# A change to a kernel

A Trainium2 kernel in raw Bass. Each change is traced through the code before it is run; then its result is given, and at the end why.

## The inputs

From the reference program:

~~~python
D_MODEL = 1024
BATCH = 1
SEQ = 256
DEPTH = 2
GRID_W = 64
CTX_LEN = 256
N_EVEN = (DEPTH + 1) // 2
N_ODD = DEPTH // 2
N_MOD = 6
FNET_GROUPS = 4
FNET_GROUP_DIM = 128
FNET_WIDTH = FNET_GROUPS * FNET_GROUP_DIM
NA_HEADS = 8
NA_HEAD_DIM = 64
NA_WIDTH = NA_HEADS * NA_HEAD_DIM
NA_KH_MAX = 8
NA_KW = 16
EVEN_IN_WIDTH = FNET_WIDTH + 3 * NA_WIDTH
EVEN_MIX_WIDTH = FNET_WIDTH + NA_WIDTH
GQA_Q_HEADS = 12
GQA_KV_HEADS = 3
GQA_HEAD_DIM = 64
GQA_Q_WIDTH = GQA_Q_HEADS * GQA_HEAD_DIM
GQA_KV_WIDTH = GQA_KV_HEADS * GQA_HEAD_DIM
Q_BLOCK = 128
ROPE_THETA = 10000.0
S5_GROUPS = 16
S5_GROUP_DIM = 16
S5_WIDTH = S5_GROUPS * S5_GROUP_DIM
S5_STATE = 64
S5_DT_MIN = 0.001
S5_DT_MAX = 0.1
ODD_IN_WIDTH = GQA_Q_WIDTH + 2 * GQA_KV_WIDTH + S5_WIDTH
ODD_MIX_WIDTH = GQA_Q_WIDTH + S5_WIDTH
D_FF_DENSE = 2816
N_EXPERTS = 8
TOP_K = 2
D_FF_EXPERT = 3584
EPS = 1e-6
NEG_INF = -1e30
kernel_name = 'hybrid_fourier_natten_gqa_s5_moe_dit'
~~~

The reference program's inputs, by name, type and shape:

~~~text
x: float32 [1, 256, 1024]
c: float32 [1, 1024]
ctx: float32 [1, 256, 1024]
c_ctx: float32 [1024]
ev_mod_w: float32 [1, 1024, 6144]
ev_mod_b: float32 [1, 6144]
ev_norm_mix: float32 [1, 1024]
ev_norm_ffn: float32 [1, 1024]
ev_w_in: float32 [1, 1024, 2048]
ev_q_gain: float32 [1, 64]
ev_k_gain: float32 [1, 64]
ev_rpb: float32 [1, 8, 15, 31]
ev_w_out: float32 [1, 1024, 1024]
ev_ffn_w1: float32 [1, 1024, 2816]
ev_ffn_w3: float32 [1, 1024, 2816]
ev_ffn_w2: float32 [1, 2816, 1024]
od_mod_w: float32 [1, 1024, 6144]
od_mod_b: float32 [1, 6144]
od_norm_mix: float32 [1, 1024]
od_norm_ffn: float32 [1, 1024]
od_w_in: float32 [1, 1024, 1408]
od_q_gain: float32 [1, 64]
od_k_gain: float32 [1, 64]
od_s5_a_re: float32 [1, 2, 16, 64]
od_s5_a_im: float32 [1, 2, 16, 64]
od_s5_log_step: float32 [1, 2, 16]
od_s5_b_re: float32 [1, 2, 16, 64, 16]
od_s5_b_im: float32 [1, 2, 16, 64, 16]
od_s5_c_re: float32 [1, 2, 16, 16, 64]
od_s5_c_im: float32 [1, 2, 16, 16, 64]
od_s5_d: float32 [1, 256]
od_s5_glu_w: float32 [1, 256, 256]
od_s5_glu_b: float32 [1, 256]
od_w_out: float32 [1, 1024, 1024]
od_router_w: float32 [1, 1024, 8]
od_router_b: float32 [1, 8]
od_exp_w1: float32 [1, 8, 1024, 3584]
od_exp_w3: float32 [1, 8, 1024, 3584]
od_exp_w2: float32 [1, 8, 3584, 1024]
~~~

## The kernel

This version passes the check below. Parts that the changes do not touch are left out, as marked.

~~~python
from contextlib import ExitStack
import numpy as np
import concourse.bass as bass
from concourse import mybir
F32 = mybir.dt.float32
F32R = mybir.dt.float32r
I32 = mybir.dt.int32
ALU = mybir.AluOpType
ACT = mybir.ActivationFunctionType
AX = mybir.AxisListType.X
P = 128
D = 1024
DC = D // P
SEQ = CTX = 256
GRID_W = 64
LAT_TILES, TILES = SEQ // P, (SEQ + CTX) // P
TOK = SEQ + CTX
HD = 64
# ... lines 19 to 22 left out
PAIRS = S5_GROUPS // 2
UNITS = 2 * PAIRS
FF = 2816
FC = FF // P
NE, FE = 8, 3584
# ... lines 28 to 52 left out
C_ID, C_REV, C_TRI, C_ONE, C_IOTA, C_MASK, C_COS, C_SIN = 0, 128, 256, 384, 512, 640, 704, 832
C_SEL, C_E16, C_ALL = 960, 962, 978
V_NORM, V_MODB, V_ARE, V_AIM, V_STEP, V_D, V_GLUB = 0, 32, 128, 144, 160, 176, 178
V_HEAD, V_RB, V_RW, V_ALL = 180, 436, 444, 508
# ... lines 57 to 59 left out
CHUNK, TAU = 8, 9
# ... lines 61 to 65 left out
def constants():
# ... lines 67 to 75 left out
    c[:, C_MASK:C_MASK + GRID_W] = np.where((k >= start) & (k < start + NA_KW), 0.0, -1e30)
# ... lines 77 to 96 left out
def build(nc, a, out):
    ctx = ExitStack()
    with ctx:
        def sb(name, shape, dt=F32):
            return ctx.enter_context(nc.sbuf_tensor(name, shape, dt))
        def sem(name):
            return ctx.enter_context(nc.semaphore(name))
        bank = [ctx.enter_context(nc.psum_tensor(f"bank{i}", [P, 512], F32)) for i in range(8)]
# ... lines 105 to 112 left out
        X = sb("X", [P, TILES, D])
        with ExitStack() as mixing:
            def mix(name, shape, dt=F32):
                return mixing.enter_context(nc.sbuf_tensor(name, shape, dt))
            S = mix("S", [P, 6656])
            HT = mix("HT", [P, 4096])
            B = mix("B", [P, FC * TOK])
        with ExitStack() as dense:
            def ffn(name, shape, dt=F32):
                return dense.enter_context(nc.sbuf_tensor(name, shape, dt))
            GF = ffn("GF", [P, 2, D])
# ... lines 124 to 127 left out
        with ExitStack() as moe:
            def exp(name, shape, dt=F32):
                return moe.enter_context(nc.sbuf_tensor(name, shape, dt))
# ... lines 131 to 140 stand in the diff
        mod = [sb(f"mod{i}", [P, 48, 2]) for i in range(2)]
        coef = sb("coef", [P, 4, DC, 2])
        ss = sb("ss", [P, TILES])
# ... lines 144 to 146 left out
        warm = sb("warm", [P, 1])
        rsum = sb("rsum", [P, 4])
        rinv = sb("rinv", [P, 4])
# ... lines 150 to 155 stand in the diff
        xn = B[:, 0:TILES * D].rearrange("p (t d) -> p t d", t=TILES)
        hn = B[:, 0:4 * TOK * 4].rearrange("p (n t c) -> p n t c", n=4, t=TILES)
        oT = B[:, 2048:2048 + DC * TOK].rearrange("p (c t) -> p c t", c=DC)
        G = S[:, 0:2 * D].rearrange("p (s d) -> p s d", s=2)
# ... lines 160 to 166 left out
        bias_raw = B[:, 8192:9216].rearrange("p (b n) -> p b n", b=2)
        prob = S[:, 1024:2560].rearrange("p (b n) -> p b n", b=3)
        pT = S[:, 2560:4608].rearrange("p (b h n) -> p b h n", b=2, h=2)
        s5v = sb("s5v", [P, 32, UNITS])
        flag = sb("flag", [P, 1], I32)
        qn = B[:, 0:1536].rearrange("p (t c) -> p t c", t=2)
        kn = B[:, 1536:3072].rearrange("p (t h b d) -> p t h b d", t=TILES, h=KVH, b=2)
        vn = B[:, 3072:3840].rearrange("p (t c) -> p t c", t=TILES)
        un = B[:, 3840:4864].rearrange("p (t c) -> p t c", t=TILES)
        oTo = B[:, 4864:6912].rearrange("p (c t) -> p c t", c=DC)
        gluw = B[:, 1536:2048].rearrange("p (k n) -> p k n", k=2)
# ... lines 178 to 188 left out
        prod = [S[:, 0:1152], B[:, 9216:10368]]
        rot0 = [B[:, 9216 + 1024 * c:10240 + 1024 * c].rearrange("p (u a) -> p u a", u=UNITS) for c in range(2)]
# ... lines 191 to 194 left out
        W_E = B[:, 6912:11008].rearrange("p (u c s) -> p u c s", u=UNITS, c=2)
        U = X[:, 2:4, :].rearrange("p b n -> p (b n)")[0:SEQ // 4, :].rearrange("p (b n) -> p b n", b=CHUNK)
        U2 = B[0:SEQ // 4, 4864:6912].rearrange("p (g m) -> p g m", g=S5_GROUPS)
# ... lines 198 to 211 left out
        def w_o(u, c, m, rows_):
            at = 576 * (u // 2) + 288 * c + 144 * (u % 2) + 16 * m
            return W_O[rows_, at:at + CHUNK * S5_DIM]
# ... lines 215 to 225 stand in the diff
        cond_landed, vec_landed, cst_landed, x_landed, dft_landed = (
            sem("cond_landed"), sem("vec_landed"), sem("cst_landed"), sem("x_landed"), sem("dft_landed"))
        dve_step, act_step, pool_step = sem("dve_step"), sem("act_step"), sem("pool_step")
        cond_ready, mod_psum, mod_row, mod_turned, mod_ready = (
            sem("cond_ready"), sem("mod_psum"), sem("mod_row"), sem("mod_turned"), sem("mod_ready"))
        coef_ready, square_sum, xn_ready, xn_turned, ht_act, ht_dve = (
            sem("coef_ready"), sem("square_sum"), sem("xn_ready"), sem("xn_turned"), sem("ht_act"), sem("ht_dve"))
        in_psum, in_copied, in_squared, in_summed, in_normed, head_ready = (
            sem("in_psum"), sem("in_copied"), sem("in_squared"), sem("in_summed"), sem("in_normed"), sem("head_ready"))
        qk_turned, qk_act, qk_dve = sem("qk_turned"), sem("qk_act"), sem("qk_dve")
        four_a, four_t, four_b, four_o = sem("four_a"), sem("four_t"), sem("four_b"), sem("four_o")
        bias_landed = [sem("bias0_landed"), sem("bias1_landed")]
        bias_ready, bias_used = sem("bias_ready"), sem("bias_used")
        scores = [sem("scores0"), sem("scores1")]
        row_max, exp_done, prob_ready, prob_turned, pt_ready, o_psum, o_ready = (
            sem("row_max"), sem("exp_done"), sem("prob_ready"), sem("prob_turned"),
            sem("pt_ready"), sem("o_psum"), sem("o_ready"))
        gate_psum, gate_ready = sem("gate_psum"), sem("gate_ready")
        res_psum, res_gated, res_done = sem("res_psum"), sem("res_gated"), sem("res_done")
        ffn_tail = sem("ffn_tail")
        up_silu, g_full, g_hi, g_lo = sem("up_silu"), sem("g_full"), sem("g_hi"), sem("g_lo")
        ht_hi, ht_lo = sem("ht_hi"), sem("ht_lo")
        mean_ready, root_ready = sem("mean_ready"), sem("root_ready")
        s5_rden, s5_raw = sem("s5_rden"), sem("s5_raw")
        prod_saved, rot_saved = [sem("prod0_saved"), sem("prod1_saved")], sem("rot_saved")
        wo_landed, wet_landed, rot_landed, u_saved, u_landed, lag_saved, t_landed = (
            sem("wo_landed"), sem("wet_landed"), sem("rot_landed"), sem("u_saved"), sem("u_landed"),
            sem("lag_saved"), sem("t_landed"))
        pad_ready, lag_psum, lag_ready, we_turned, we_act, we_dve, u_turned, ut_act, ut_dve = (
            sem("pad_ready"), sem("lag_psum"), sem("lag_ready"), sem("we_turned"), sem("we_act"), sem("we_dve"),
            sem("u_turned"), sem("ut_act"), sem("ut_dve"))
        u_act, u_dve = sem("u_act"), sem("u_dve")
        s5_e, s5_e_used, s5_prev, s5_y, y_turned, y5s_ready = (
            sem("s5_e"), sem("s5_e_used"), sem("s5_prev"), sem("s5_y"), sem("y_turned"), sem("y5s_ready"))
        y5_gelu, glu_landed, glu_psum, glu_sig, ssm_ready = (
            sem("y5_gelu"), sem("glu_landed"), sem("glu_psum"), sem("glu_sig"), sem("ssm_ready"))
        logits, top_gap, top_exp, sel_ready, ranks, flag_ready = (
            sem("logits"), sem("top_gap"), sem("top_exp"), sem("sel_ready"), sem("ranks"), sem("flag_ready"))
        pick_ready, pick_turned, gta_act, gta_dve = (
# ... lines 265 to 270 stand in the diff
        e_scatter, e_added, gte_ready = sem("e_scatter"), sem("e_added"), sem("gte_ready")
        final_ready, halves_reused = sem("final_ready"), sem("halves_reused")
        out_done = sem("out_done")
        block = ctx.enter_context(nc.Block())
# ... lines 275 to 307 left out
        def XN(q, t):
            if q == 1:
                return B[:, 6144 + D * t:6144 + D * (t + 1)]
            if q == 2 and t >= 2:
                return B[:, 8704 + D * (t - 2):8704 + D * (t - 1)]
            return xn[:, t, :]
# ... lines 314 to 330 left out
        (R_L, R_EQ, R_L2, R_C, R_O1, R_O2, R_SEL, R_GATE, R_POS, R_POS2, R_T) = range(11)
        @block.sync
        def _(sp):
# ... lines 334 to 367 left out
            for b in range(CHUNK):
                src = bass.AP(scr_lag.tensor, (CHUNK - 1 - b) * S5_DIM,
# ... lines 370 to 374 left out
            def expert_half(e, n, u, wait):
                h = (2 * S_MOE + u) % HALVES
                if wait:
                    sp.wait_ge(unit_done, F_UNITS + E_UNITS * n + u - HALVES + 1)
                    sp.sem_inc(halves_reused, 1)
# ... lines 380 to 403 left out
        def _(pe):
# ... lines 405 to 540 left out
            def gate_row(q, x):
                layer, m, streams = GATES[q]
                s, half = divmod(x, 2)
                k = 2 * sum(GATES[i][2] for i in range(q)) + x
                if k >= 1:
                    pe.wait_ge(gate_ready, k)
# ... lines 547 to 553 left out
            def w_out(slot0, tiles, oTv, r0, gate):
                for b in range(2 * tiles):
                    t, half = divmod(b, 2)
                    if t == 0:
                        wait_slot(pe, slot0 + half)
# ... lines 559 to 569 left out
            def dense_swiglu(r0):
                for u, what in enumerate(F_ORDER):
# ... lines 572 to 588 left out
                    else:
# ... lines 590 to 592 left out
                        if kh == 0:
                            if d == 0 and q:
                                pe.wait_ge(res_gated, r0 + 8 * q - 4)
                            if d == 0 and q == 0:
                                pe.wait_ge(gate_ready, 8)
# ... lines 598 to 668 left out
            def s5_tables():
# ... lines 670 to 678 left out
                for g in range(S5_GROUPS):
                    if g % 8 == 0:
                        pe.wait_ge(u_act if g == 0 else u_dve, 1)
                    mm = pe.transpose(bank[6 + g // 8][:, 64 * (g % 8):64 * (g % 8) + 64], U2[:, g, :], ident[0:64, 0:64])
# ... lines 683 to 713 left out
            def s5_out(q):
# ... lines 715 to 717 left out
                half = slice(64 * (q % 2), 64 * (q % 2) + 64)
                for x in range(5):
                    for j in range(4):
# ... lines 721 to 724 left out
                        else:
                            d, c = divmod(x - 1, 2)
                            u = PAIRS * d + g // 2
                            mm = pe.matmul(o, Sp[half, c, u, :], w_o(u, c, 1 - d, half), start=False, stop=(x == 4))
                if q == 3:
                    mm.then_inc(s5_y, 1)
            def s5_turn():
                pe.wait_ge(y5_gelu, 1)
                for b in range(CHUNK):
                    for h in range(2):
                        mm = pe.matmul(bank[7][64 * h:64 * h + 64, 64 * b:64 * b + 64],
                                       gel[:, 64 * b:64 * b + 64],
                                       ident.rearrange("p (l h a) -> p l h a", l=2, h=2)[:, :, h, :],
# ... lines 738 to 779 left out
            tri, one = cst[:, C_TRI:C_TRI + P], cst[:, C_ONE:C_ONE + P]
            sel = s5v[:, R_SEL, :]
# ... lines 782 to 785 left out
            mm.then_inc(ranks, 1)
            def gather(e, scatters):
                pe.wait_ge(e_added, scatters)
                for h in range(2):
# ... lines 790 to 798 stand in the diff
                pe.wait_ge(heT_lo, W13_SLOTS * n + m + 1)
                for j in range(2):
                    mm = pe.transpose(bank[2 + m % 2][:, j * P:(j + 1) * P], he[:, m % 2, j * P:(j + 1) * P], ident)
                mm.then_inc(e_turned, 1)
            def expert(e, rnd):
                n = e + NE * rnd
                g = F_UNITS + E_UNITS * n
                pe.wait_ge(xe_lo, n + 1 + rnd)
                for u in range(E_UNITS):
# ... lines 808 to 822 left out
                    else:
                        v = u - 2 * W13_SLOTS
                        pe.wait_ge(heT_lo, 2 + W13_SLOTS * n + v + 1)
                        for k in range(2):
                            c = 2 * v + k
                            for h in range(2):
                                for x, (i, j) in enumerate(PASSES):
                                    mm = pe.matmul(bank[4 + h][:, :], heTr[:, i, c, :],
                                                   w[j][:, D * k + 512 * h:D * k + 512 * h + 512],
# ... lines 832 to 839 left out
            def scatter(i, gathers, h):
                if h == 0:
                    pe.wait_ge(gte_ready, i + 1)
                pe.wait_ge(y_lo, 2 * i + h + 1)
                for t in range(2):
# ... lines 845 to 849 left out
                    for j in range(2):
                        mm = pe.matmul(bank[6 + k % 2][:, :], gTe[:, t * P:(t + 1) * P],
                                       yer[:, j, h * 512:(h + 1) * 512], start=(j == 0), stop=(j == 1))
                    mm.then_inc(e_scatter, 1)
            def experts(rnd):
# ... lines 855 to 870 stand in the diff
                pe.wait_ge(gta_dve, 2 * (rnd + 1))
                pe.wait_ge(slot_gates_kept, rnd + 1)
                with pe.Fori(0, NE) as e:
                    expert(e, rnd)
                for h in range(2):
                    scatter(NE + (NE + 1) * rnd, NE + (NE + 1) * rnd, h)
# ... lines 877 to 882 left out
        def _(act):
            act.dma_start(cond, a["cond"]).then_inc(cond_landed, 16)
            act.dma_start(vec[:, :], a["vec"]).then_inc(vec_landed, 16)
            act.dma_start(cst[:, :], a["cst"]).then_inc(cst_landed, 16)
# ... lines 887 to 892 left out
            act.activation(silc, cond.rearrange("p (k s) -> p k s", s=32),
                           ACT.Silu).then_inc(cond_ready, 1)
# ... lines 895 to 914 left out
            def modulate(q):
                layer, sh, sc = NORMS[q][0:3]
                act.wait_ge(coef_ready, q + 1)
                for c in range(0, DC, 2):
# ... lines 919 to 922 left out
                    for s in range(NORMS[q][3] // 2):
                        ins = act.activation(dst[:, s * SEQ:(s + 1) * SEQ], bank[c % 4 + (4 if q == 1 else 0)][:, s * SEQ:(s + 1) * SEQ],
                                             ACT.Identity, bias=mod[layer][:, sh + c, s:s + 1],
                                             scale=coef[:, q, c, s:s + 1])
                    ins.then_inc(ht_act, 1)
                    for cc in (c, c + 1) if q == 1 else ():
                        act.wait_ge(ht_act if cc == c else ht_dve, (DC + cc) // 2 + 1)
                        act.activation(hTr[:, 0, cc, :], hf[:, cc % 4, :], ACT.Copy).then_inc(ht_hi, 1)
            squares(0)
            modulate(0)
            for j in range(16):
                n, t = divmod(j, 4)
                act.wait_ge(in_psum, j + 1)
                if n in (0, 3):
                    act.activation(hn[:, n, t, :], bank[4 + j % 4][:, :], ACT.Copy).then_inc(in_copied, 1)
# ... lines 938 to 942 left out
            for j in range(0, 8, 2):
                act.wait_ge(qk_turned, j + 1)
                act.activation(hT[:, j, :], bank[0][:, :], ACT.Copy).then_inc(qk_act, 1)
            for u in range(8):
# ... lines 947 to 949 left out
                act.activation(T1[:, u % 2, :], bank[4 + u % 2][:, :], ACT.Copy).then_inc(four_t, 1)
            def attention(steps, j0):
                n = len(steps)
                for r in range(n + 1):
# ... lines 954 to 962 left out
                    for h in range(2) if r else ():
# ... lines 964 to 969 left out
                        act.activation(pT[:, k % 2, h, 0:keys], bank[3 + i % 2][:, 0:keys], ACT.Copy).then_inc(pt_ready, 1)
                    if steps is ODD_STEPS:
                        s5_step(r)
            def s5_step(r):
                if r == 8:
                    act.wait_ge(s5_y, 1)
                    for h in range(2):
                        ins = act.activation(gel.rearrange("p (b q h n) -> p h q b n", b=CHUNK, q=2, h=2)[:, h, :, :, :],
                                             bank[6 + h][:, 0:256].rearrange("p (q b n) -> p q b n", q=2, b=CHUNK),
                                             ACT.Gelu_apprx_tanh)
                    ins.then_inc(y5_gelu, 1)
                if r == 9:
                    act.wait_ge(y_turned, 1)
                    for k in range(2):
                        ins = act.activation(y5s[:, k, :].rearrange("p (a b) -> p b a", b=CHUNK),
                                             bank[7][:, :].rearrange("p (b k a) -> p b k a", b=CHUNK, k=2)[:, :, k, :],
                                             ACT.Copy)
                    ins.then_inc(y5s_ready, 1)
                if r == 10:
                    act.wait_ge(glu_psum, 1)
                    for m in range(2):
                        ins = act.activation(y5[:, m, :], bank[6][:, m * SEQ:(m + 1) * SEQ], ACT.Sigmoid,
                                             bias=vec[:, V_GLUB + m:V_GLUB + m + 1])
                    ins.then_inc(glu_sig, 1)
            def gate_row(q, x):
                s, half = divmod(x, 2)
                k = 2 * sum(GATES[i][2] for i in range(q)) + x
                if q and x == 0:
                    act.wait_ge(res_gated, [0, 8, 8 + RES_FFN, 12 + RES_FFN][q])
# ... lines 999 to 1006 stand in the diff
            def split(g, h):
                act.wait_ge(half_landed[h % HALVES], 16 * (h // HALVES + 1))
                if g >= HALVES:
                    act.wait_ge(unit_done, g - HALVES + 1)
                n = unit_width(g)
                act.activation(part(0, h, n), ring[:, h % HALVES, 0:n], ACT.Copy).then_inc(split_hi, 1)
# ... lines 1013 to 1019 left out
            for u, what in enumerate(F_ORDER):
# ... lines 1021 to 1025 left out
                if m == 0:
                    act.wait_ge(unit_done, u + 1)
                    for f in range(2):
                        if n:
                            act.wait_ge(g_full, 2 * n)
                        act.activation(sil[:, f, :], bank[f][:, :], ACT.Silu).then_inc(up_silu, 1)
                else:
                    for f in range(2):
                        act.wait_ge(g_full, 2 * n + f + 1)
                        act.activation(gTr[:, 0, (2 * n + f) % max(FG), :], gf[:, f, :], ACT.Copy).then_inc(g_hi, 1)
                if u < 4:
                    gate_row(1, u)
            act.activation(warm[:, 0:1], cst[:, C_ONE:C_ONE + 1], ACT.Sqrt)
            squares(2)
            modulate(2)
            for i, (n, t) in enumerate(IN_JOBS):
                act.wait_ge(in_psum, 16 + i + 1)
                ps = bank[4 + i % 4]
                if n == 0:
                    act.activation(un[:, t, :], ps[:, 0:256], ACT.Copy).then_inc(in_copied, 1)
# ... lines 1046 to 1050 left out
                if n == 3:
                    act.activation(vn[:, t, :], ps[:, 192:384], ACT.Copy).then_inc(in_copied, 1)
                root(hss[:, 0:w_ // HD])
            for k in range(1, 8, 2):
                act.wait_ge(we_turned, k + 1)
                act.activation(W_E[:, 2 * k:2 * k + 2, :, :].rearrange("p u c s -> p (u c s)"), bank[2 + k % 3][:, :],
                               ACT.Copy).then_inc(we_act, 1)
            act.wait_ge(u_landed, 16)
            act.activation(U2[:, 0:8, :].rearrange("p g (b n) -> p b g n", b=CHUNK),
                           U[:, :, 0:128].rearrange("p b (g n) -> p b g n", g=8), ACT.Copy).then_inc(u_act, 1)
            act.wait_ge(pad_ready, 1)
            for h in range(2):
                act.wait_ge(u_turned, h + 1)
                act.activation(UT[0][:, 8 * h:8 * h + 8, :].rearrange("p g a -> p (g a)"), bank[6 + h][:, :],
                               ACT.Copy).then_inc(ut_act, 1)
            for j in range(8, 14, 2):
                act.wait_ge(qk_turned, j + 1)
                jj = j - 8
                act.activation(HT[:, 512 * jj:512 * jj + 512], bank[0][:, :], ACT.Copy).then_inc(qk_act, 1)
            act.wait_ge(qk_turned, 14)
            act.dma_start(gluw, a["od_s5_glu_w"][0].rearrange("(k p) n -> p k n", p=P)).then_inc(glu_landed, 16)
            def split_unit(n, u):
# ... lines 1073 to 1075 left out
                act.activation(part(0, h), ring[:, h % HALVES, :], ACT.Copy).then_inc(split_hi, 1)
            attention(ODD_STEPS, ATTN_E)
            for x in range(2):
                gate_row(2, x)
            act.wait_ge(ssm_ready, 1)
            split_unit(0, 0)
# ... lines 1082 to 1087 stand in the diff
                gate_row(3, x)
            act.wait_ge(top_gap, 1)
            act.activation(s5v[:, R_T, 4:6], s5v[:, R_T, 2:4], ACT.Exp).then_inc(top_exp, 1)
            def tasks(n, u, rnd):
                g = F_UNITS + E_UNITS * n
# ... lines 1093 to 1099 stand in the diff
                    turned(n, W13_SLOTS - 1)
                if u == 2 * W13_SLOTS + GATHER_AT:
                    gathered(n + rnd + 1)
# ... lines 1103 to 1108 stand in the diff
            def gathered(i):
                act.wait_ge(e_gather, 2 * i + 1)
                for c in range(4):
                    ins = act.activation(xf[:, c, :], bank[6][:, c * P:(c + 1) * P], ACT.Identity,
                                         bias=mod[1][:, M_SH2 + c, 0:1], scale=coef[:, 3, c, 0:1])
                ins.then_inc(xf_act, 1)
                act.wait_ge(xf_act, i + 1)
                act.wait_ge(xf_dve, i + 1)
                act.activation(xer[:, 0, :, :], xf[:, :, :], ACT.Copy).then_inc(xe_hi, 1)
            def turned(n, m):
                act.wait_ge(e_turned, W13_SLOTS * n + m + 1)
                act.activation(heTr[:, 0, 2 * m:2 * m + 2, :], bank[2 + m % 2][:, 0:2 * P]
                               .rearrange("p (c s) -> p c s", c=2), ACT.Copy).then_inc(heT_hi, 1)
            def expert(n, rnd, last):
                act.activation(warm[:, 0:1], cst[:, C_ONE:C_ONE + 1], ACT.Silu)
# ... lines 1124 to 1131 left out
            def experts(rnd):
                if rnd:
                    act.wait_ge(e_scatter, 4 * (NE + 1))
                for g in range(0, 4, 2):
                    act.wait_ge(pick_turned, 4 * rnd + g + 1)
                    act.activation(gTall[:, 2 * g:2 * g + 2, :].rearrange("p e t -> p (e t)"), bank[2 + g][:, :],
                                   ACT.Copy).then_inc(gta_act, 1)
                gathered((NE + 1) * rnd)
                for u in range(AHEAD + 1) if rnd else ():
                    split_unit(NE * rnd, u)
                with act.Fori(0, NE - 1) as e:
                    expert(e + NE * rnd, rnd, False)
                expert(NE - 1 + NE * rnd, rnd, True)
# ... lines 1145 to 1150 left out
        def _(dve):
            steps = [0]
            def step(ins):
                steps[0] += 1
                ins.then_inc(dve_step, 1)
                dve.wait_ge(dve_step, steps[0])
# ... lines 1157 to 1170 left out
            def modulated(layer, lo, hi, norms):
# ... lines 1172 to 1187 left out
                if layer:
                    dve.sem_inc(mod_ready, 1)
            def normed(q):
                tiles = NORMS[q][3]
                dve.wait_ge(square_sum, sum(NORMS[i][3] for i in range(q + 1)))
                rsqrt_mean(rstd[:, 0:tiles], ss[:, 0:tiles], D)
# ... lines 1194 to 1196 left out
            def normed_tile(q, t):
                dve.wait_ge(square_sum, sum(NORMS[i][3] for i in range(q)) + t + 1)
                rsqrt_mean(rstd[:, t:t + 1], ss[:, t:t + 1], D)
                dve.tensor_scalar(XN(q, t), X[:, t, :], rstd[:, t:t + 1], None, ALU.mult).then_inc(xn_ready, 1)
            def modulate(q):
                layer, sh = NORMS[q][0:2]
                for c in range(1, DC, 2):
# ... lines 1204 to 1207 left out
                    for s in range(NORMS[q][3] // 2):
                        ins = dve.tensor_scalar(dst[:, s * SEQ:(s + 1) * SEQ], bank[c % 4 + (4 if q == 1 else 0)][:, s * SEQ:(s + 1) * SEQ],
                                                coef[:, q, c, s:s + 1], mod[layer][:, sh + c, s:s + 1],
                                                ALU.mult, ALU.add)
                    ins.then_inc(ht_dve, 1)
                    for cc in (c - 1, c) if q == 1 else ():
                        dve.wait_ge(ht_hi, cc + 1)
                        dve.tensor_tensor(hTr[:, 1, cc, :], hf[:, cc % 4, :], hTr[:, 0, cc, :].bitcast(F32),
                                          ALU.subtract).then_inc(ht_lo, 1)
            def gated_sum(half_tiles, r0, banks, buf, gate, wait):
                for k, (half, t) in enumerate(half_tiles):
                    r = r0 + k
                    dve.wait_ge(gate_ready, wait + (2 * (t // 2) + half + 1 if buf is tmp else 0))
# ... lines 1221 to 1224 left out
                    dve.tensor_tensor(buf[:, r % 2, :], bank[banks[k]][:, :],
                                      gate[:, t // 2, half * 512:(half + 1) * 512], ALU.mult).then_inc(res_gated, 1)
# ... lines 1227 to 1231 left out
            dve.reciprocal(s5v[:, 1, :], s5v[:, 1, :]).then_inc(s5_rden, 1)
# ... lines 1233 to 1305 left out
            def split(g):
                h, n = 2 * S_FFN + g, unit_width(g)
                dve.wait_ge(split_hi, g + 1)
                dve.tensor_tensor(part(1, h, n), ring[:, h % HALVES, 0:n], part(0, h, n).bitcast(F32),
                                  ALU.subtract).then_inc(split_lo, 1)
# ... lines 1311 to 1323 left out
            for u, what in enumerate(F_ORDER):
                if u + AHEAD < F_UNITS:
                    split(u + AHEAD)
                if what[0] == "up" and what[2] == 1:
# ... lines 1328 to 1334 left out
                    for f in range(2):
                        c = (2 * n + f) % max(FG)
                        dve.wait_ge(g_hi, 2 * n + f + 1)
                        dve.tensor_tensor(gTr[:, 1, c, :], gf[:, f, :], gTr[:, 0, c, :].bitcast(F32),
                                          ALU.subtract).then_inc(g_lo, 1)
# ... lines 1340 to 1379 left out
            for h in range(2):
                zero_lag = lag[:, h, 112:128]
                ins = dve.scalar_tensor_tensor(out=zero_lag, in0=cst[:, C_E16:C_E16 + 16],
                                               scalar=vec[:, V_D + h:V_D + h + 1], in1=zero_lag,
                                               op0=ALU.mult, op1=ALU.add)
            step(ins)
            dve.sem_inc(lag_ready, 1)
# ... lines 1387 to 1390 left out
            def s5_step(r):
                d, x = divmod(r, 6)
                if d < 2:
# ... lines 1394 to 1399 left out
                    if x == 0:
# ... lines 1401 to 1407 left out
                        dve.sem_inc(s5_e_used, 1)
                    if x == 1:
                        dve.tensor_tensor(zz[0][:, of, :], zz[0][:, of, :], t0, ALU.add)
                        step(dve.tensor_tensor(zz[1][:, of, :], zz[1][:, of, :], t1, ALU.subtract))
                    if 1 <= x < 4:
                        for y in ((0, 1, 2), (3, 4, 5), (6, 7))[x - 1]:
                            u = PAIRS * d + y
                            r8 = s5v[:, S_R, u:u + 1].to_broadcast([P, 64])
                            for c in range(2):
                                ins = dve.tensor_tensor_scan(zz[c][:, u, :], r8, zz[c][:, u, :], 0.0, ALU.mult, ALU.add)
                        step(ins)
# ... lines 1419 to 1424 left out
                    if x == 5:
                        o = [Sp[:, c, of, :] if d == 0 else Sp[:, c, of, ::-1] for c in range(2)]
                        dve.tensor_tensor(o[0], b[0], b[1], ALU.subtract)
                        step(dve.tensor_tensor(o[1], b[2], b[3], ALU.add))
                        dve.sem_inc(s5_prev, 1)
# ... lines 1430 to 1433 left out
            def split_unit(n, u):
                h = 2 * S_MOE + u
                dve.wait_ge(split_hi, F_UNITS + E_UNITS * n + u + 1)
                dve.tensor_tensor(part(1, h), ring[:, h % HALVES, :], part(0, h).bitcast(F32),
                                  ALU.subtract).then_inc(split_lo, 1)
            halves2 = [(half, t) for t in range(2) for half in range(2)]
            gated_sum(halves2[:1], 8 + RES_FFN, [3], tmp, G, 8)
            split_unit(0, 0)
            gated_sum(halves2[1:2], 9 + RES_FFN, [4], tmp, G, 8)
            split_unit(0, 1)
            gated_sum(halves2[2:3], 10 + RES_FFN, [5], tmp, G, 8)
            normed_tile(3, 0)
            gated_sum(halves2[3:], 11 + RES_FFN, [6], tmp, G, 8)
            normed_tile(3, 1)
            modulate(3)
            def R(i):
                return s5v[:, i, :].rearrange("p (t e) -> p t e", t=2)
            def wide(x):
                return x.unsqueeze(2).to_broadcast([P, 2, NE])
            top = s5v[:, R_T, :]
            dve.wait_ge(logits, 1)
            step(dve.tensor_tensor(R(R_L), bank[2][:, 0:16].rearrange("p (t e) -> p t e", t=2),
                                   vec[:, V_RB:V_RB + 8].unsqueeze(1).to_broadcast([P, 2, NE]), ALU.add))
            step(dve.tensor_scalar(R(R_C), cst[:, C_IOTA:C_IOTA + 8].unsqueeze(1).to_broadcast([P, 2, NE]),
                                   -1.0, float(NE), ALU.mult, ALU.add))
# ... lines 1459 to 1465 left out
                    step(dve.scalar_tensor_tensor(out=R(R_L2), in0=R(hot), scalar=-3.0e38, in1=R(R_L),
                                                  op0=ALU.mult, op1=ALU.add))
            step(dve.tensor_tensor(R(R_SEL), R(R_O1), R(R_O2), ALU.add))
# ... lines 1469 to 1474 stand in the diff
            step(dve.tensor_tensor(top[:, 6:8], top[:, 0:2], top[:, 4:6], ALU.mult))
            dve.tensor_tensor(R(R_O1), R(R_O1), wide(top[:, 0:2]), ALU.mult)
            step(dve.tensor_tensor(R(R_O2), R(R_O2), wide(top[:, 6:8]), ALU.mult))
            step(dve.tensor_tensor(R(R_GATE), R(R_O1), R(R_O2), ALU.add))
            dve.wait_ge(ranks, 1)
            step(dve.tensor_copy(s5v[:, R_POS, :], bank[3][:, 0:16]))
            step(dve.tensor_scalar(s5v[:, R_POS2, :], bank[3][:, 0:16], -float(P), None, ALU.add))
            step(dve.tensor_reduce(top[:, 14:15], bank[3][:, 16:24], AX, ALU.max))
            dve.tensor_scalar(flag[:, :], top[:, 14:15], float(P), None, ALU.is_gt).then_inc(flag_ready, 1)
            def tasks(n, u, rnd):
                g = F_UNITS + E_UNITS * n
# ... lines 1486 to 1492 stand in the diff
                if u == 2 * W13_SLOTS:
                    turned(n, W13_SLOTS - 1)
                if u == 2 * W13_SLOTS + GATHER_AT:
                    gathered(n + rnd + 1)
                if u == E_UNITS - 1:
                    dve.wait_ge(slot_gate_ready, n + 1)
                    for h in range(2):
                        dve.wait_ge((y_hi0, y_hi1)[h], n + 1)
                        dve.scalar_tensor_tensor(out=yer[:, 1, h * 512:(h + 1) * 512], in0=bank[4 + h][:, :],
                                                 scalar=gate_slot, in1=yer[:, 0, h * 512:(h + 1) * 512].bitcast(F32),
                                                 op0=ALU.mult, op1=ALU.subtract).then_inc(y_lo, 1)
            def turned(n, m):
                dve.wait_ge(heT_hi, W13_SLOTS * n + m + 1)
                o = heTr[:, :, 2 * m:2 * m + 2, :].rearrange("p i c s -> p i (c s)")
                dve.tensor_tensor(o[:, 1], bank[2 + m % 2][:, 0:2 * P], o[:, 0].bitcast(F32),
                                  ALU.subtract).then_inc(heT_lo, 1)
            def gathered(i):
                dve.wait_ge(e_gather, 2 * i + 2)
                for c in range(4, 8):
                    ins = dve.tensor_scalar(xf[:, c, :], bank[7][:, (c - 4) * P:(c - 3) * P], coef[:, 3, c, 0:1],
                                            mod[1][:, M_SH2 + c, 0:1], ALU.mult, ALU.add)
                ins.then_inc(xf_dve, 1)
                dve.wait_ge(xe_hi, i + 1)
                dve.tensor_tensor(xer[:, 1, :, :], xf[:, :, :], xer[:, 0, :, :].bitcast(F32),
                                  ALU.subtract).then_inc(xe_lo, 1)
# ... lines 1518 to 1523 left out
            def expert(n, rnd, last):
# ... lines 1525 to 1530 left out
                    if u in SCATTER_AT:
                        scattered(n + rnd, SCATTER_AT.index(u))
                if not last:
# ... lines 1534 to 1550 stand in the diff
                dve.tensor_copy(gate_all, bank[1][:, 0:NE]).then_inc(slot_gates_kept, 1)
                for g in range(1, 4, 2):
                    dve.wait_ge(pick_turned, 4 * rnd + g + 1)
# ... lines 1554 to 1559 stand in the diff
                    expert(e + NE * rnd, rnd, False)
                expert(NE - 1 + NE * rnd, rnd, True)
                for h in range(2):
                    scattered(NE + (NE + 1) * rnd, h)
            dve.sem_inc(e_gated, 2)
            dve.sem_inc(heT_lo, 2)
            dve.sem_inc(e_added, 1)
            experts(0)
            crowded = dve.value_load(flag[0:1, 0:1], min_val=0, max_val=1)
            with dve.If(crowded > 0):
                experts(1)
# ... lines 1571 to 1577 stand in the diff
        def _(pool):
            steps = [0]
            def step(ins):
                steps[0] += 1
                ins.then_inc(pool_step, 1)
                pool.wait_ge(pool_step, steps[0])
            def residual(half_tiles, r0, buf):
                for k, (half, t) in enumerate(half_tiles):
                    r = r0 + k
                    pool.wait_ge(res_gated, r + 1)
                    x = X[:, t, half * 512:(half + 1) * 512]
                    pool.tensor_tensor(x, x, buf[:, r % 2, :], ALU.add).then_inc(res_done, 1)
            def cmul(o, x, y, t):
# ... lines 1591 to 1594 left out
                pool.tensor_tensor(o[0], t[0], t[1], ALU.subtract)
                step(pool.tensor_tensor(o[1], t[2], t[3], ALU.add))
            def V(i, n=1):
                return s5v[:, i:i + n, :].rearrange("p a u -> p (a u)")
# ... lines 1599 to 1729 left out
            pool.dma_start(scr_rot, B[:, 9216:11264]).then_inc(rot_saved, 16)
# ... lines 1731 to 1735 left out
            for d in range(2):
                for c in range(2):
                    for i in range(2):
                        src = (W_ET[64 * i:64 * i + 64, 2048 * d:2048 * d + 2048]
                               .rearrange("p (k c v s) -> p k c v s", k=4, c=2, v=2)[:, :, c, :, 112 - 112 * d:128 - 112 * d])
                        ins = pool.tensor_copy(pad[64 * i:64 * i + 64, c, PAIRS * d:PAIRS * d + PAIRS, 16 * i:16 * i + 16]
                                               .rearrange("p (k v) n -> p k v n", v=2), src)
            step(ins)
            pool.sem_inc(pad_ready, 1)
            for i, (n, t) in enumerate(IN_JOBS[4:]):
# ... lines 1746 to 1752 left out
                ins = pool.tensor_tensor(v, v, over_heads(vec[:, V_HEAD + hg * HD:V_HEAD + (hg + 1) * HD]), ALU.mult)
                if t < LAT_TILES:
# ... lines 1755 to 1761 left out
                    ins = pool.tensor_tensor(v, v, r, ALU.add)
                if n == 3:
                    step(ins)
                    ins = pool.tensor_copy(kn[:, t, :, 1, :], kn[:, t, :, 0, :])
                ins.then_inc(head_ready, 1)
            residual([(half, t) for t in range(2) for half in range(2)], 8 + RES_FFN, tmp)
            def experts(rnd):
# ... lines 1769 to 1771 left out
                if rnd:
                    pool.wait_ge(e_scatter, 4 * (NE + 1))
                pool.memset(gTe[:, :].bitcast(F32), 0.0).then_inc(gte_ready, 1)
                with pool.Fori(0, NE) as e:
# ... lines 1776 to 1779 left out
                    pool.wait_ge(y_lo, 2 * (n + rnd) + 2)
                    pool.tensor_copy(gate_slot, gate_all[:, bass.ds(e, 1)]).then_inc(slot_gate_ready, 1)
# ... lines 1782 to 1853 left out
~~~

## The check

Each version is built for the chip and then run in the instruction-level simulator with its race detector on. The run must end, and the outputs must be finite and agree with the reference within bounds. A version can fail by a data race, a semaphore race, a deadlock, NaN or inf, wrong values, a read of memory that it has not written, or a refusal by the build. The simulator fills memory that was never written with NaN and refuses most reads of bytes that still belong to an earlier tile.

## Change 1, to the kernel above

~~~diff
--- before.py
+++ after.py
@@ -131,10 +131,15 @@
             heTr = exp("heTr", [P, 2, EC, P], F32R)
             xer = exp("xer", [P, 2, DC, P], F32R)
             he = exp("he", [P, 2, 256])
-            sile = exp("sile", [P, 2, 256])
+            sile0 = exp("sile", [P, 256])
             gTe = exp("gTe", [P, SEQ], F32R)
-            exp("held_xn", [P, 256 + 6400])
+            g2a = exp("g2a", [P, 512])
+            xnlo = exp("xnlo", [P, 2, D], F32R)
+            pickr = exp("pickr", [P, NE + 1, 2, P], F32R)
+            exp("held_turned", [P, 2048])
             yer = exp("yer", [P, 2, D], F32R)
+            xnr = exp("xnr", [P, 2, D], F32R)
+            g2b = exp("g2b", [P, 512])
         sb("held", [P, 6656 + 4096 + FC * TOK])
         cst = sb("cst", [P, C_ALL])
         vec = sb("vec", [P, V_ALL])
@@ -150,6 +155,8 @@
         ident = cst[:, C_ID:C_ID + P]
         rev = cst[:, C_REV:C_REV + P]
         fold = cst[:, C_SEL:C_SEL + 2]
+        G2 = [g2a[:, :], g2b[:, :]]
+        sile = [sile0[:, :], cst[:, C_MASK:C_MASK + 256]]
         cond = rows[:, 8 * D:8 * D + 32 * DC]
         silc = rows[:, 8 * D + 32 * DC:8 * D + 64 * DC].rearrange("p (k s) -> p k s", s=32)
         hT = HT[:, :].rearrange("p (c t) -> p c t", c=DC)
@@ -215,11 +222,9 @@
         def w_et(u, c):
             at = 512 * (u // 2) + 256 * c + 128 * (u % 2)
             return W_ET[:, at:at + 128]
-        pick = B[:, 2048:4352].rearrange("p (t e s) -> p t e s", t=2, e=NE + 1)
         gTall = B[:, 4352:6400].rearrange("p (e t) -> p e t", e=NE)
-        xf = B[:, 8448:9472].rearrange("p (c s) -> p c s", c=DC)
+        xf = B[:, 6400:7424].rearrange("p (c s) -> p c s", c=DC)
         gate_all, gate_slot = s5v[:, 11, 0:NE], rsum[:, 0:1]
-        G2 = B[:, 9472:10496]
         acc = X[:, 2:4, :]
         half_landed = [sem(f"half{i}_landed") for i in range(HALVES)]
         split_hi, split_lo, unit_done = sem("split_hi"), sem("split_lo"), sem("unit_done")
@@ -265,6 +270,7 @@
             sem("pick_ready"), sem("pick_turned"), sem("gta_act"), sem("gta_dve"))
         slot_gates, slot_gates_kept, slot_gate_ready = sem("slot_gates"), sem("slot_gates_kept"), sem("slot_gate_ready")
         y_hi0, y_hi1, y_lo = sem("y_hi0"), sem("y_hi1"), sem("y_lo")
+        xn_hi, xn_lo = sem("xn_hi"), sem("xn_lo")
         e_gather, xf_act, xf_dve, xe_hi, xe_lo, e_silu, e_gated, e_turned, heT_hi, heT_lo = (
             sem("e_gather"), sem("xf_act"), sem("xf_dve"), sem("xe_hi"), sem("xe_lo"), sem("e_silu"),
             sem("e_gated"), sem("e_turned"), sem("heT_hi"), sem("heT_lo"))
@@ -790,9 +796,11 @@
                     for j in range(4):
                         c = 4 * h + j
                         for t in range(2):
-                            mm = pe.matmul(bank[6 + h][:, j * P:(j + 1) * P], xn[:, t, c * P:(c + 1) * P],
-                                           pick[:, t, bass.ds(e, 1), :].rearrange("p o s -> p (o s)"),
-                                           start=(t == 0), stop=(t == 1))
+                            for i in range(2):
+                                x = (xnr, xnlo)[i][:, t, c * P:(c + 1) * P]
+                                mm = pe.matmul(bank[6 + h][:, j * P:(j + 1) * P], x,
+                                               pickr[:, bass.ds(e, 1), t, :].rearrange("p o s -> p (o s)"),
+                                               start=(t == 0 and i == 0), stop=(t == 1 and i == 1))
                     mm.then_inc(e_gather, 1)
             def turn_hidden(n, m):
                 pe.wait_ge(e_gated, 2 + W13_SLOTS * n + m + 1)
@@ -855,16 +863,18 @@
                 pe.wait_ge(pick_ready, rnd + 1)
                 if rnd == 0:
                     pe.wait_ge(gate_ready, 12)
+                    pe.wait_ge(xn_hi, 2)
+                    pe.wait_ge(xn_lo, 2)
                 gather(0, 4 * (NE + 1) * rnd + 1)
                 for g in range(4):
                     for j in range(2):
                         for t in range(2):
                             mm = pe.transpose(bank[2 + g][:, (2 * j + t) * P:(2 * j + t + 1) * P],
-                                              pick[:, t, 2 * g + j, :], ident)
+                                              pickr[:, 2 * g + j, t, :].bitcast(F32), ident)
                     mm.then_inc(pick_turned, 1)
                 for e in range(NE):
                     for t in range(2):
-                        mm = pe.matmul(bank[1][:, e:e + 1], pick[:, t, e, :], s5v[:, R_GATE, 8 * t + e:8 * t + e + 1],
+                        mm = pe.matmul(bank[1][:, e:e + 1], pickr[:, e, t, :].bitcast(F32), s5v[:, R_GATE, 8 * t + e:8 * t + e + 1],
                                        start=(t == 0), stop=(t == 1))
                 mm.then_inc(slot_gates, 1)
                 pe.wait_ge(gta_act, 2 * (rnd + 1))
@@ -999,8 +1009,8 @@
                 if q % 2 == 0 and x == 0:
                     act.wait_ge(prob_turned, 2 * len(EVEN_STEPS) + (2 * len(ODD_STEPS) if q else 0))
                 act.wait_ge(gate_psum, k + 1)
-                g = (G[:, s, :], GF[:, s, :], G[:, s, :], G2)[q]
-                act.activation(g[:, half * 512:(half + 1) * 512], bank[7][:, :], ACT.Copy).then_inc(gate_ready, 1)
+                g = G2[half] if q == 3 else (G, GF, G)[q][:, s, half * 512:(half + 1) * 512]
+                act.activation(g, bank[7][:, :], ACT.Copy).then_inc(gate_ready, 1)
             attention(EVEN_STEPS, 0)
             for x in range(4):
                 gate_row(0, x)
@@ -1082,6 +1092,8 @@
             split_unit(0, 1)
             squares(3)
             modulate(3)
+            for t in range(2):
+                act.activation(xnr[:, t, :], xn[:, t, :], ACT.Copy).then_inc(xn_hi, 1)
             for u in range(2, AHEAD + 1):
                 split_unit(0, u)
             for x in range(2):
@@ -1093,7 +1105,7 @@
                 if u < 2 * W13_SLOTS and u % 2 == 1:
                     m = u // 2
                     act.wait_ge(unit_done, g + u + 1)
-                    act.activation(sile[:, m % 2, :], bank[m % 2][:, 0:256], ACT.Silu).then_inc(e_silu, 1)
+                    act.activation(sile[m % 2], bank[m % 2][:, 0:256], ACT.Silu).then_inc(e_silu, 1)
                     if m >= 1:
                         turned(n, m - 1)
                 if u == 2 * W13_SLOTS:
@@ -1103,6 +1115,7 @@
                 if u == E_UNITS - 1:
                     act.wait_ge(unit_done, g + E_UNITS)
                     act.wait_ge(slot_gate_ready, n + 1)
+                    act.wait_ge(xe_lo, n + rnd + 2)
                     for h in range(2):
                         act.activation(yer[:, 0, h * 512:(h + 1) * 512], bank[4 + h][:, :], ACT.Copy,
                                        scale=gate_slot).then_inc((y_hi0, y_hi1)[h], 1)
@@ -1469,6 +1482,10 @@
             dve.tensor_tensor(top[:, 2:4], top[:, 10:12], top[:, 8:10], ALU.subtract).then_inc(top_gap, 1)
             dve.sem_inc(sel_ready, 1)
             dve.memset(acc[:, :, :], 0.0)
+            for t in range(2):
+                dve.wait_ge(xn_hi, t + 1)
+                dve.tensor_tensor(xnlo[:, t, :], xn[:, t, :], xnr[:, t, :].bitcast(F32),
+                                  ALU.subtract).then_inc(xn_lo, 1)
             dve.wait_ge(top_exp, 1)
             step(dve.tensor_scalar(top[:, 0:2], top[:, 4:6], 1.0, None, ALU.add))
             step(dve.reciprocal(top[:, 0:2], top[:, 0:2]))
@@ -1486,7 +1503,7 @@
                 if u < 2 * W13_SLOTS and u % 2 == 1:
                     m = u // 2
                     dve.wait_ge(e_silu, W13_SLOTS * n + m + 1)
-                    dve.tensor_tensor(he[:, m % 2, :], sile[:, m % 2, :], bank[m % 2][:, 256:512],
+                    dve.tensor_tensor(he[:, m % 2, :], sile[m % 2], bank[m % 2][:, 256:512],
                                       ALU.mult).then_inc(e_gated, 1)
                     if m >= 1:
                         turned(n, m - 1)
@@ -1534,17 +1551,14 @@
                     split_unit(n + 1, AHEAD)
             def experts(rnd):
                 iota, rank = cst[:, C_IOTA:C_IOTA + P], (R_POS, R_POS2)[rnd]
-                if rnd:
-                    dve.sem_inc(y_lo, 2)
                 for e in range(NE):
                     for t in range(2):
                         c = 8 * t + e
-                        ins = dve.tensor_scalar(pick[:, t, e, :], iota, s5v[:, rank, c:c + 1],
+                        ins = dve.tensor_scalar(pickr[:, e, t, :], iota, s5v[:, rank, c:c + 1],
                                                 s5v[:, R_SEL, c:c + 1], ALU.is_equal, ALU.mult)
                 ins.then_inc(pick_ready, 1)
                 if rnd == 0:
-                    dve.memset(yer[:, :, :].bitcast(F32), 0.0).then_inc(y_lo, 2)
-                    dve.memset(pick[:, :, NE, :], 0.0)
+                    dve.memset(pickr[:, NE, :, :].bitcast(F32), 0.0)
                     for u in range(2, AHEAD + 1):
                         split_unit(0, u)
                 dve.wait_ge(slot_gates, rnd + 1)
@@ -1554,6 +1568,8 @@
                     dve.tensor_copy(gTall[:, 2 * g:2 * g + 2, :].rearrange("p e t -> p (e t)"),
                                     bank[2 + g][:, :]).then_inc(gta_dve, 1)
                 gathered((NE + 1) * rnd)
+                dve.wait_ge(xe_lo, (NE + 1) * rnd + 1)
+                dve.memset(yer[:, :, :].bitcast(F32), 0.0).then_inc(y_lo, 2)
                 for u in range(AHEAD + 1) if rnd else ():
                     split_unit(NE * rnd, u)
                 with dve.Fori(0, NE - 1) as e:
@@ -1571,7 +1587,7 @@
             for t in range(2):
                 for h in range(2):
                     x = acc[:, t, h * 512:(h + 1) * 512]
-                    step(dve.tensor_tensor(x, x, G2[:, h * 512:(h + 1) * 512], ALU.mult))
+                    step(dve.tensor_tensor(x, x, G2[h], ALU.mult))
                     o = X[:, t, h * 512:(h + 1) * 512]
                     dve.tensor_tensor(o, o, x, ALU.add).then_inc(final_ready, 1)
         @block.gpsimd
~~~

### Trace

**Step 1. The diff, hunk by hunk.**
- Allocations: `sile` shrinks to 256 columns; `g2a`, `xnlo`, `pickr`, `xnr` and `g2b` are new; `held_xn` becomes `held_turned`.
- Aliases: `G2` becomes two halves, and `sile[1]` lies on `cst[:, 640:896]`.
- Views: `pick` is removed and `xf` moves to B 6400:7424.
- Semaphores: `xn_hi` and `xn_lo` are new.
- PE gather: four F32R matmuls per column block.
- PE experts: new waits; transposes and slot gates read `pickr`.
- ACT: `gate_row(3)` target, the `xnr` copies, `sile[m % 2]`, and a new `xe_lo` wait before `yer`.
- DVE: `xnlo`, `pickr` writes, and the `yer` memset moved behind `gathered` in both rounds; the round-1 `sem_inc(y_lo, 2)` goes.
- Final multiply: reads `G2[h]`.

**Step 2. Where do the new tensors land?** S, HT and B take 6656 + 4096 + 11264 = 22016 columns, with B from 10752. Before, `held_xn` (256 + 6400) followed `gTe` and `yer` followed it. Its form fits a span from 10496 to 17152, which is B 6400. That puts `sile` at 9728; this base is inferred from sizes.
- `sile0` 9728:9984, `gTe` 9984:10240, `g2a` 10240:10752 (HT 3584:4096).
- `xnlo` 10752:12800 = B 0:2048.
- `pickr` has 9·2·128 = 2304 columns: B 2048:4352, the old `pick` bytes.
- `held_turned` B 4352:6400, exactly `gTall`.
- `yer` B 6400:8448, `xnr` B 8448:10496, `g2b` B 10496:11008.

The end is 21760, below 22016. The space fits the held region.

**Step 3. Does `xnlo` destroy `xn` too soon?** It occupies `xn` tiles 0 and 1 exactly, so `xnlo = xn - xnr` is in place, element on element. ACT reads `xn` first and raises `xn_hi`; DVE waits for 1, then 2. The PE transposes of `xn` are earlier: DVE has run `modulate(3)`, which consumes their PSUM output. Its odd blocks end with c = 7; the wait lines inside it are left out. PE gathers only after `pe.wait_ge(xn_lo, 2)`. In-place order is closed by `dve.wait_ge(xn_hi, t + 1)`.

**Step 4. Can the new waits form a cycle?** ACT copies `xnr` before `gate_row(3)` and before its `top_gap` wait. DVE raises `top_gap` and `sel_ready` before waiting on `xn_hi`. PE needs both counts only in `experts(0)`. ACT's copies need no result from that stage. No cycle appears.

**Step 5. Previous holders of `xnr` and `g2b`.** B 8448:11008 held `W_E` (6912:11008) and rotation data. S5 matmuls read `W_E` earlier on PE; MATMULs complete in program order by the Trainium skill's TensorE page. ACT reaches the copies only after `modulate(3)`, which rests on later PE transposes. DVE's S5 steps precede `normed_tile(3, ...)`. Old `xf` and `G2` were in this range and have moved. The range is free.

**Step 6. Does `g2a` hit live `hT`?** HT is `(c t)` with 512 columns per c. Block 7 of the latent tiles is HT 3584:3840, under `g2a`. If the router reads it there, PE's gate row must follow the logits. PE's order of `gate_row(3)` and logits is in the left-out lines. ACT does wait on `gate_psum`, so a later PE gate row covers it. This remains a risk, not a shown fault.

**Step 7. Does `sile[1]` overwrite live constants?** It spans 640:896: mask, all of cos (704:832), and 64 columns of sin. The first write is expert 0, u = 3, after its `unit_done`. RoPE feeds odd attention through `head_ready`, which is finished by then. MoE reads visible here are identity (0:128), tri, one and iota (512:640), all below 640; `fold` starts at 960. The mask is for even attention. Nothing printed reads the overwritten columns later.

**Step 8. Alternation of `sile`.** m = 0 uses `sile0`, m = 1 the alias, m = 2 `sile0` again. Between them ACT calls `turned(n, m - 1)`, whose `e_turned` needs PE after `e_gated`. Thus before m = 2 writes slot 0, DVE's m = 0 read is done. m = 13, if W13 has 14 slots, uses slot 1 in the same way.

**Step 9. `xf` over `yer[:, 0]`.** Both are B 6400:7424. For expert 0, `gathered(0)` writes `xf`; DVE waits `xe_hi` 1, subtracts, raises `xe_lo` to 1, waits on it, then clears `yer` and adds 2 to `y_lo`. ACT's read of `xf` preceded `xe_hi`. That closes the memset's reads.

At the end of expert 0 ACT waits `xe_lo` 0+0+2 = 2, so `gathered(1)` has consumed `xf`. For n = 4 the count is 6 and the last call was `gathered(5)`. For n = 7 it is 9, and `gathered(8)` gives 9. In round 1, n = 8 asks 11 and `gathered(10)` supplies 11. The counts match and the producing call precedes the last unit.

**Step 10. Can `xf` for n + 1 overwrite `yer` still being scattered?** ACT and DVE wait on `e_gather`, and `gather` begins with `pe.wait_ge(e_added, scatters)`. Scatter and gather share banks 6 and 7, so that wait protects the banks, and the scatter's matmuls finish before it. The count in the expert loop is left out. The initial count 4·9·rnd + 1 equals every addition of earlier rounds plus the seed. The printed function supports scatter before gather; DVE's later `gathered` then follows too.

**Step 11. `y_lo` counts after the move.** Round 0: memset gives 2, eight experts give 16, total 18; scatter index 8, half 1 asks 18. Round 1: the memset gives 20; scatter 9 asks 19 and 20. Pool's first wait asks 2(0+0)+2 = 2, and in round 1 2(8+1)+2 = 20. The memset depends on gather 0, issued before any expert scatter, so no cycle arises. In round 1, `gathered(9)` follows PE's scatter 8, so clearing `yer` is safe.

**Step 12. Operands and values.** Both gather operands are F32R; transposes and slot gates use F32 bitcasts. `pickr` is written for e = 0..7 and zeroed at 8. Indexing `[:, ds(e,1), t, :]` yields P by 1 by 128. Each block starts at (t, i) = (0, 0) and stops at (1, 1), groups consecutive, so clearing bank bits does not disturb a running sum. Selectors are 0 or 1, and high plus low restores nearly all of `xn`. `memset(...bitcast(F32))` follows the same operand form as `yer`.

**Step 13. Weighing.** No certain failure emerges. The riskiest new access is `xf` over `yer[:, 0]`; `act.wait_ge(xe_lo, n + rnd + 2)` closes one side, and the `e_added` wait inside `gather` the other. The residual risk is `g2a` over `hT` block 7, and the unseen expert-loop count. The forecast is a pass.

Verdict before the run: it passes the check (chance of passing: 75 in 100).

### Result

The version passed the check. It also gave the right result on a Trainium2 chip.

## Why change 1 passed

A near version read memory that it had not written, or went out of bounds:

~~~text
RuntimeError: Attempt to read data for sbuf tensor pickr (id: 27) accessed memory that's potentially conflicting with
  - B (line 116, 
~~~

From that version to this one:

~~~diff
--- before.py
+++ after.py
@@ -1559,4 +1559,5 @@
                 ins.then_inc(pick_ready, 1)
                 if rnd == 0:
+                    dve.memset(pickr[:, NE, :, :].bitcast(F32), 0.0)
                     for u in range(2, AHEAD + 1):
                         split_unit(0, u)
~~~

The easiest place to break was the ninth selector block. Only e = 0 to 7 of `pickr` are filled, by `for e in range(NE)`. Yet a round gathers nine times: `gathered(n + rnd + 1)` with n = 7 and rnd = 0 asks `e_gather` for 2·8+1 = 17 on ACT and 18 on DVE. PE's ninth gather therefore likely reads block 8 through `pickr[:, bass.ds(e, 1), t, :]`; its loop call is left out. The line that keeps this right is `dve.memset(pickr[:, NE, :, :].bitcast(F32), 0.0)`, the successor of the memset on `pick`.

Order holds too. The memset comes after `pick_ready`, so that semaphore does not cover it. But DVE issues it before `gathered(0)`, whose subtract raises `xe_lo`, and `pe.wait_ge(xe_lo, n + 1 + rnd)` stands at the head of each expert. VectorE's queue is strict FIFO by the Trainium skill's TensorE page; that the earlier memset has also finished by then is likely.

The near version lacks exactly this memset. Its message names a read of `pickr` conflicting with `B`. `pickr` was now its own tensor over B's old columns, so unwritten block 8 still held B's bytes. The rule against such a read comes from the check and the message; the reading instruction is not printed, so the ninth gather is likely.

The trace in hindsight. Step 12 decided it: "`pickr` is written for e = 0..7 and zeroed at 8" is the fact the near version lacked. The trace gave it half a sentence, did not show that a ninth gather reads the block, did not order the memset before that read, and ranked `xf` over `yer` as riskiest instead. Step 2 inferred the base 9728; steps 5, 6, 8 and 10 lean on left-out lines, step 8 on a guessed 14 slots. The pass settles, for the simulator and the paths that ran, the doubts about `g2a` over `hT` block 7 and the expert-loop counts; the separate chip run gave the right result.

To carry over. When a scratch view becomes its own tensor laid over an older one, list every index its readers reach, the padding block of a prefetching loop included. Check that each is written under the new name and ordered before that read.
